# A change to a kernel

A Trainium2 kernel in Tile. Each change is traced through the code before it is run; then its result is given, and at the end why.

## The inputs

From the reference program:

~~~python
D_MODEL = 1024
BATCH = 1
SEQ = 2048
DEPTH = 1
HEAD_DIM = 64
MIX_WIDTH = D_MODEL
FOX_HEADS = (MIX_WIDTH // 2) // HEAD_DIM
SWA_Q_HEADS = (MIX_WIDTH // 2) // HEAD_DIM
SWA_KV_HEADS = 2
SWA_GROUP = SWA_Q_HEADS // SWA_KV_HEADS
WINDOW = 128
Q_BLOCK = 128
ROPE_THETA = 10000.0
RMS_EPS = 1e-6
FOX_W = FOX_HEADS * HEAD_DIM
SWA_W = SWA_Q_HEADS * HEAD_DIM
SWA_KV_W = SWA_KV_HEADS * HEAD_DIM
IN_SIZES = (FOX_W, FOX_W, FOX_W, FOX_HEADS, FOX_W, SWA_W, SWA_KV_W, SWA_KV_W, SWA_W)
IN_WIDTH = FOX_W * 4 + FOX_HEADS + SWA_W * 2 + SWA_KV_W * 2
kernel_name = "hybrid_fox_swa_sink_parallel_heads"
_drawn_inputs = setup_inputs
def setup_inputs(seed: int = 0) -> dict:
    key = jax.random.key(seed)
    ks = jax.random.split(key, 12)
    x = jax.random.normal(ks[0], (BATCH, SEQ, D_MODEL), jnp.float32)
    c = jax.random.normal(ks[1], (BATCH, D_MODEL), jnp.float32)
    positions = jnp.broadcast_to(jnp.arange(SEQ, dtype=jnp.int32)[None, :], (BATCH, SEQ))
    w_ada = jax.random.normal(ks[2], (DEPTH, D_MODEL, 3 * D_MODEL), jnp.float32) * (0.5 * D_MODEL ** -0.5)
    b_ada = jax.random.normal(ks[3], (DEPTH, 3 * D_MODEL), jnp.float32) * 0.02
    g_pre = 1.0 + 0.1 * jax.random.normal(ks[4], (DEPTH, D_MODEL), jnp.float32)
    w_in = jax.random.normal(ks[5], (DEPTH, D_MODEL, IN_WIDTH), jnp.float32) * D_MODEL ** -0.5
    b_fgate = jax.random.uniform(ks[6], (DEPTH, FOX_HEADS), jnp.float32, 1.0, 4.0)
    sinks = jax.random.normal(ks[7], (DEPTH, SWA_Q_HEADS), jnp.float32)
    w_out = jax.random.normal(ks[8], (DEPTH, MIX_WIDTH, D_MODEL), jnp.float32) * MIX_WIDTH ** -0.5
    g_post = 1.0 + 0.1 * jax.random.normal(ks[9], (DEPTH, D_MODEL), jnp.float32)
    return {"x": x, "c": c, "positions": positions, "w_ada": w_ada, "b_ada": b_ada,
            "g_pre": g_pre, "w_in": w_in, "b_fgate": b_fgate, "sinks": sinks,
            "w_out": w_out, "g_post": g_post}
def setup_inputs(seed=0):
    import zlib
    import numpy as np
    out = dict(_drawn_inputs(seed))
    spreads = {}
    factors = {'sinks': 8.0}
    for name, (base, spread) in spreads.items():
        noise = np.random.default_rng([zlib.crc32(name.encode()), seed]).standard_normal(out[name].shape)
        drawn = base * np.exp(spread * noise) if base else spread * noise
        out[name] = __import__('jax').numpy.asarray(drawn.astype(out[name].dtype))
    for name, factor in factors.items():
        out[name] = (out[name] * factor).astype(out[name].dtype)
    return out
~~~

## The kernel

This version passes the check below. Parts that the changes do not touch are left out, as marked.

~~~python
import math
from contextlib import ExitStack
import concourse.bass as bass
import concourse.tile as tile
from concourse import mybir
from concourse.bass_isa import ReduceOp
from concourse.masks import make_identity
from concourse._compat import with_exitstack
F32 = mybir.dt.float32
F16 = mybir.dt.float16
BF16 = mybir.dt.bfloat16
I32 = mybir.dt.int32
# ... lines 13 to 15 left out
P = 128
S = 2048
D = 1024
KT = D // P
NB = S // P
CH = 512
NCH = S // CH
# ... lines 23 to 26 left out
VB = P + 8
# ... lines 28 to 35 left out
def hybrid_layer(
    ctx: ExitStack,
# ... lines 38 to 51 left out
):
    nc = tc.nc
    V, A, G, PE, SP = nc.vector, nc.scalar, nc.gpsimd, nc.tensor, nc.sync
    xs, os_ = x[0], out[0]
    w_ada0, w_in0, w_out0 = w_ada[0], w_in[0], w_out[0]
    DRAM = bass.MemoryType.DRAM
    PSUM = bass.MemoryType.PSUM
    dram = ctx.enter_context(tc.tile_pool(name="dram", bufs=1, space=DRAM))
    bkx = ExitStack()
    ps_bk = bkx.enter_context(tc.tile_pool(name="ps_bk", bufs=1, space=PSUM, reuse_waits="tile"))
    psx = ExitStack()
    ps_x = psx.enter_context(tc.tile_pool(name="ps_x", bufs=5, space=PSUM, reuse_waits="tile"))
    const = ctx.enter_context(tc.tile_pool(name="const", bufs=1))
    small = ctx.enter_context(tc.tile_pool(name="small", bufs=4))
    o_d = [dram.tile([CH, D], F32, name=f"o_d{t}") for t in range(NCH)]
    z_d = dram.tile([KT, P, S], F32, name="z_d")
# ... lines 68 to 74 left out
    def rsqrt_mean(dst, ss, n):
        v = sm(n, "rs_v")
        V.tensor_scalar(v[:], ss, 1.0 / D, EPS, op0=ALU.mult, op1=ALU.add)
        y = sm(n, "rs_y")
        h = small.tile([P, n], I32, tag="rs_h", name="rs_h")
        V.tensor_scalar(h[:], v[:].bitcast(I32), 1, None, op0=ALU.logical_shift_right)
        V.tensor_scalar(y[:].bitcast(I32), h[:], -1, 0x5F3759DF, op0=ALU.mult, op1=ALU.add)
        V.tensor_scalar(v[:], v[:], -0.5, None, op0=ALU.mult)
        for it in range(3):
            t = sm(n, "rs_t")
            if n == 1:
                V.scalar_tensor_tensor(t[:], y[:], y[:], v[:], op0=ALU.mult, op1=ALU.mult)
            else:
                V.tensor_tensor(t[:], y[:], y[:], op=ALU.mult)
                V.tensor_tensor(t[:], t[:], v[:], op=ALU.mult)
            y2 = dst if it == 2 else sm(n, "rs_y")
            V.scalar_tensor_tensor(y2[:], t[:], 1.5, y[:], op0=ALU.add, op1=ALU.mult)
            y = y2
    def root_scale(dst, ss):
        h = small.tile([P, 1], I32, tag="rs_h", name="sc_h")
# ... lines 95 to 100 stand in the diff
    wpq = right.enter_context(tc.tile_pool(name="wpq", bufs=1, side="right"))
    mxp = right.enter_context(tc.tile_pool(name="mxp", bufs=3, side="right"))
    early = ExitStack()
    def early_pool(name, bufs):
        return early.enter_context(tc.tile_pool(name=name, bufs=bufs, side="right", reuse_waits="tile"))
    xin, hst, vbw = early_pool("xin", 4), early_pool("hst", 3), early_pool("vbw", 1)
# ... lines 107 to 113 stand in the diff
    wmx = const.tile([P, 32], F32, name="wmx")
    wmt = [const.tile([P, 32], F32, name=f"wmt{n}") for n in range(2)]
    V.memset(wmx[:], 0.0)
    Gp = const.tile([P, KT], F32, name="Gp")
    Shp = const.tile([P, KT], F32, name="Shp")
    ident = const.tile([P, P], F32, name="ident")
    identh = const.tile([P, P], F16, name="identh")
    lift = const.tile([P, 1], F32, name="lift")
    pfl = const.tile([P, 1], F32, name="pfl")
    csum = const.tile([P, 8, NB], F32, name="csum")
    dmask = const.tile([P, P], BF16, name="dmask")
    triu = const.tile([P, P], F32, name="triu")
    ones = const.tile([P, P], F32, name="ones")
    sil = const.tile([P, KT], F32, name="sil")
    kf = const.tile([P, 1], F32, name="kf")
    mxs = const.tile([P, 4], F32, name="mxs")
# ... lines 130 to 134 left out
    wsc = const.tile([P, KT], F32, name="wsc")
# ... lines 136 to 141 left out
    held, order_ = set(), [0, 1, 2]
# ... lines 143 to 155 left out
    def after(n, f):
        late.append([n, f])
# ... lines 158 to 165 left out
    def w_load(key, pieces, eng=None):
        width = VB if key == "vb" else P
        raw = (vbw if key == "vb" else wpool).tile([P, KT, width], F32, tag="wraw", name=f"wr_{key}")
        o = 0
        for col0, n in pieces:
            (eng or G).dma_start(raw[:, :, o:o + n], w_in0[:, col0:col0 + n].rearrange("(k p) n -> p k n", p=P))
            o += n
        wq[key] = [raw]
    def w_max(key):
# ... lines 175 to 178 left out
        def put():
            G.dma_start(md[:].rearrange("(b j) o -> b (j o)", b=4),
                    mt[:].rearrange("(b r) j -> b r j", b=4)[:, 0, :])
            wq[key].append(md)
        if lag[0]:
            after(lag[0], put)
        else:
            put()
    def w_back(key):
        mxr = mxp.tile([P, P], F32, tag="mxr", name="mxr")
        G.dma_start(mxr[:], wq[key].pop().rearrange("p o -> (p o)").partition_broadcast(P))
        wq[key].append(mxr)
    def w_scale(key):
        floor = key[:2] == "qk"
        raw, mxr = wq[key]
        if key in first:
# ... lines 195 to 205 left out
        wq[key] = [raw, pw, sw]
    def w_high(key):
        raw, pw, sw = wq[key]
        width = VB if key == "vb" else P
        pool = vbw if key == "vb" else wpq if key[0] in "qk" else wpool
        whl = pool.tile([P, 2, KT, width], F16, tag="whl", name=f"wh_{key}")
        A.activation(whl[:, 0], raw[:], AF.Identity, scale=sw[:])
        wq[key].append(whl)
    def w_low(key, part, parts=2):
        raw, pw, sw, whl = wq[key]
        ks = slice(KT * part // parts, KT * (part + 1) // parts)
        V.scalar_tensor_tensor(whl[:, 1, ks], raw[:, ks], sw[:], whl[:, 0, ks], op0=ALU.mult, op1=ALU.subtract)
        if part == parts - 1:
# ... lines 219 to 225 left out
    scl, isc, czs, kaps = {}, {}, {}, {}
    def col(name):
        return const.tile([P, 1], F32, name=name)
    def w_done(key):
        kind, j = key[:2], key[2:]
        pw = pws[key]
        if kind == "qk":
# ... lines 233 to 243 left out
        else:
            czs[key] = col(f"cz_{key}")
            V.tensor_scalar(czs[key][:], pw[:], pH[:], 2.0 ** -29, op0=ALU.mult, op1=ALU.mult)
            n = int(j) + (4 if kind == "zb" else 0)
            V.tensor_tensor(fac8[:, n:n + 1], kaps["vb" if kind == "zb" else f"va{j}"][:], czs[key][:], op=ALU.mult)
    def pieces(key):
# ... lines 250 to 252 left out
        if kind == "qk":
            return [(OFF_QA + j * 64, 64), (OFF_KA + j * 64, 64)]
        return [({"qb": OFF_QB, "kb": OFF_KB, "va": OFF_VA, "za": OFF_ZA, "zb": OFF_ZB}[kind] + j * P, P)]
    def proj_units(key, ci, evac):
        st_ = {}
        def unit(k):
            if k == 0:
                st_[0] = bank(True)
            whl, ps = wq[key], bk[st_[0]][:]
            for n, (a, b) in enumerate(((0, 0), (0, 1), (1, 0))):
                PE.matmul(ps, whl[:, a, k, :], hT[ci][:, b, k, :],
                          start=(k == 0 and n == 0), stop=(k == KT - 1 and n == 2))
            if k == KT - 1:
                evac(ps, lambda: release(st_[0]))
        return [lambda k=k: unit(k) for k in range(KT)]
    def value_units(key, ci, dst):
        st_ = {}
        def unit(n_):
            if n_ == 0:
                st_[0] = bank(True)
            whl, ps = wq[key], bk[st_[0]][:]
            u = n_ // 2
            for k in range(4 * (n_ % 2), 4 * (n_ % 2) + 4):
                for n, (a, b) in enumerate(((0, 0), (1, 0), (0, 1))):
                    PE.matmul(ps[:, u * P:(u + 1) * P], hT[ci][:, a, k, u * P:(u + 1) * P], whl[:, b, k, :],
                              start=(k == 0 and n == 0), stop=(k == KT - 1 and n == 2))
            if n_ == 7:
                hi, lo = dst()
                pv4 = ps.rearrange("p (t h d) -> p t h d", t=4, h=2)
                after(1, lambda: A.activation(hi, pv4, AF.Copy, scale=PS_SCALE))
                def low():
                    for h in range(2):
                        V.scalar_tensor_tensor(lo[:, :, h], pv4[:, :, h], PS_SCALE, hi[:, :, h],
                                               op0=ALU.mult, op1=ALU.subtract)
                    release(st_[0])
                after(2, low)
# ... lines 289 to 308 stand in the diff
        else:
            xt[t] = (xlate["pool"] if t >= 12 else xin).tile([P, D], F32, tag="xt", name=f"xt{t}")[:]
        SP.dma_start(xt[t], xs[t * P:(t + 1) * P, :])
    def squares(ci, us=range(4)):
        if ci not in rstd:
            rstd[ci] = sm(4, "ss"), sm(4, "rst")
        for u in us:
            junk = hst.tile([P, D], BF16, tag="junk", name="junk", bufs=1)
            A.activation(junk[:], xt[ci * 4 + u], AF.Square, accum_out=rstd[ci][0][:, u:u + 1])
    def root(ci):
        ss, rst = rstd[ci]
        rsqrt_mean(rst, ss[:], 4)
    def normal(ci, us=range(4)):
        for u in us:
            t, r = ci * 4 + u, rstd[ci][1][:, u:u + 1]
            if ci == 0 or (ci == 1 and u % 2):
                A.activation(xt[t], xt[t], AF.Copy, scale=r)
            else:
                V.tensor_scalar(xt[t], xt[t], r, None, op0=ALU.mult)
    def turn(ci, k):
        px = ps_x.tile([P, CH], F32, tag="x", name="px")
        for u in range(4):
            PE.transpose(px[:, u * P:(u + 1) * P], xt[ci * 4 + u][:, k * P:(k + 1) * P], ident[:])
        hf = hst.tile([P, CH], F32, tag="hf", name="hf")
        hi, lo = hT[ci][:, 0, k, :], hT[ci][:, 1, k, :]
        high = k % 2 == 0 if ci else k in (0, 4)
        def scaled():
            for dst in ([hi] if high else []) + [hf[:]]:
                A.activation(dst, px[:], AF.Identity, scale=Gp[:, k:k + 1], bias=Shp[:, k:k + 1])
        def split():
            if not high:
                V.tensor_copy(hi, hf[:])
            V.tensor_tensor(lo, hf[:], hi, op=ALU.subtract)
        return scaled, split
    def turn_x(ci, k):
        scaled, split = turn(ci, k)
        after(1, scaled)
        after(2, split)
    def spread(g):
        gr, gc = slice(32 * g, 32 * g + 32), slice(g * CH, (g + 1) * CH)
        for r in range(4):
            rr = slice(32 * r, 32 * r + 32)
            SP.dma_start(cosT[rr, gc], cs_[gr, :])
            SP.dma_start(sinT[rr, gc], (sp_ if r % 2 else sn_)[gr, :])
    start = ExitStack()
    st = start.enter_context(tc.tile_pool(name="start", bufs=1, reuse_waits="tile"))
    wad = start.enter_context(tc.tile_pool(name="wad", bufs=8, reuse_waits="tile"))
    with tc.manual_schedule():
        rows = st.tile([P, P], F32, name="rows")
        posi = st.tile([P, CH], I32, name="posi")
        ifr = st.tile([P, 1], F32, name="ifr")
        A.dma_start(ifr[:], inv_freq)
        for g in range(4):
            A.dma_start(posi[32 * g:32 * g + 32, :], positions[0, g * CH:(g + 1) * CH].partition_broadcast(32))
# ... lines 363 to 365 left out
        SP.dma_start(rows[0:8], c[0].rearrange("(k p) -> k p", p=P))
        SP.dma_start(rows[8:16], g_pre[0].rearrange("(k p) -> k p", p=P))
        SP.dma_start(rows[16:40], b_ada[0].rearrange("(k p) -> k p", p=P))
        wa = {}
        def load_ada(half, k):
            wa[half, k] = wad.tile([P, D], F32, tag="wa", name=f"wa{half}{k}")
            SP.dma_start(wa[half, k][:], w_ada0[k * P:(k + 1) * P, half * D:(half + 1) * D])
# ... lines 373 to 375 left out
        for key in first[:2]:
            w_load(key, pieces(key))
        G.dma_start(snk[:], sinks[0].partition_broadcast(P))
        G.dma_start(bfg[:], b_fgate[0].partition_broadcast(P))
        V.tensor_copy(identh[:], ident[:])
        PE.transpose(bk[0][:, :P], rows[:], ident[:])
        cols = st.tile([P, 40], F32, name="cols")
        V.tensor_copy(cols[:], bk[0][:, :40])
        th = st.tile([P, KT], F32, name="th")
        A.activation(th[:], cols[:, 0:8], AF.Tanh, scale=0.5)
        hc = st.tile([P, KT], F32, name="hc")
        V.tensor_scalar(hc[:], cols[:, 0:8], 0.5, None, op0=ALU.mult)
        V.scalar_tensor_tensor(sil[:], th[:], 1.0, hc[:], op0=ALU.add, op1=ALU.mult)
        silb = st.tile([P, KT, 32], F32, name="silb")
        V.tensor_copy(silb[:], sil[:].unsqueeze(2).broadcast_to([P, KT, 32]))
        sel = st.tile([P, P], F32, name="sel")
# ... lines 392 to 395 left out
        arow = [st.tile([P, D], F32, name=f"arow{n}") for n in range(2)]
# ... lines 397 to 402 left out
        def ada_row(half, n):
            A.activation(arow[half][:, n * CH:(n + 1) * CH], pm[half][n][:], AF.Copy)
# ... lines 405 to 412 left out
        zero = st.tile([P, 2 * P], F32, name="zero")
        V.memset(zero[:], 0.0)
        bm1 = st.tile([P, 2 * P], F32, name="bm1")
        G.affine_select(bm1[:], zero[:], [[-1, 2 * P]], ALU.is_ge, NEG, base=P, channel_multiplier=1)
        G.affine_select(bmask[:], bm1[:], [[1, 2 * P]], ALU.is_ge, NEG, base=-1, channel_multiplier=-1)
        dm32 = st.tile([P, P], F32, name="dm32")
        G.affine_select(dm32[:], zero[:, :P], [[-1, P]], ALU.is_ge, NEG, base=0, channel_multiplier=1)
        G.affine_select(triu[:], ones[:], [[1, P]], ALU.is_ge, 0.0, base=0, channel_multiplier=-1)
        ang = st.tile([P, CH], F32, name="ang")
        kh = st.tile([P, CH], F32, name="kh")
        kl = st.tile([P, CH], F32, name="kl")
# ... lines 424 to 430 left out
        V.tensor_tensor(kl[:], kl[:], kh[:], op=ALU.subtract)
        rest, parts = TWO_PI, []
        for _ in range(3):
            e = math.floor(math.log2(rest))
            q = 2.0 ** (e - 11)
            part = math.floor(rest / q) * q
            parts.append(part)
            rest -= part
        for part in parts:
            for kk in (kh, kl):
                V.scalar_tensor_tensor(ang[:], kk[:], -part, ang[:], op0=ALU.mult, op1=ALU.add)
# ... lines 442 to 446 left out
        A.activation(sp_[:], ang[:], AF.Sin)
        V.scalar_tensor_tensor(kh[:], ang[:], -1.0, ang[:], op0=ALU.mult, op1=ALU.max)
        V.tensor_scalar(kh[:], kh[:], -1.0, math.pi / 2, op0=ALU.mult, op1=ALU.add)
        A.activation(cs_[:], kh[:], AF.Sin)
        A.activation(sn_[:], sp_[:], AF.Copy, scale=-1.0)
        A.activation(dmask[:], dm32[:], AF.Copy)
        def col8(name):
            return st.tile([P, KT], F32, name=name)
# ... lines 455 to 458 left out
        w_load("zb0", pieces("zb0"), SP)
        for t in range(4, 8):
            load_x(t)
        w_load("zb1", pieces("zb1"), SP)
        for k in range(0, KT, 2):
            ada_two(1, k)
        mx3 = st.tile([P, 3], F32, name="mx3")
        for n, key in enumerate(first[:2]):
            V.tensor_reduce(mx3[:, n:n + 1], wq[key][0][:], axis=AX.XY, op=ALU.max, apply_absolute_value=True)
        def over_all(cols_, dst, name):
            n = cols_.shape[1]
            PE.transpose(bk[0][0:n, 0:P], cols_, ident[:])
            m = st.tile([n, 1], F32, name=f"m{name}")
            V.tensor_reduce(m[:], bk[0][0:n, 0:P], axis=AX.X, op=ALU.max)
            d = st.tile([n, n], F32, name=f"d{name}")
# ... lines 474 to 477 left out
        for n, key in enumerate(first[:2]):
# ... lines 479 to 494 left out
        pre = st.tile([P, 1], F32, name="pre")
# ... lines 496 to 505 left out
        rm = st.tile([P, 2], F32, name="rm")
# ... lines 507 to 509 left out
        rmx = st.tile([P, 1], F32, name="rmx")
# ... lines 511 to 518 left out
        bm = st.tile([P, 1], F32, name="bm")
# ... lines 520 to 522 left out
        ipH = st.tile([P, 1], F32, name="ipH")
# ... lines 524 to 542 left out
        for key in ("kb", "vb"):
# ... lines 544 to 547 left out
    def open_fox():
# ... lines 549 to 552 left out
        fxv = right.enter_context(tc.tile_pool(name="fxv", bufs=1, side="right", reuse_waits="tile"))
        vt = fx["vt"] = fxv.tile([P, NB, 8, VW], F16, name="vt")
        fx["lk"] = fxv.tile([P, 3, NB], F16, name="lk")
        fx["lq"] = [fxv.tile([P, 2, 4], F16, name=f"lq{n}") for n in range(2)]
        fx["cst"] = cst = fxv.tile([P, 2, XR], F16, name="cst")
# ... lines 558 to 565 left out
    def swa_pool(name, bufs, **kw):
        return swa.enter_context(tc.tile_pool(name=name, bufs=bufs, reuse_waits="tile", **kw))
    op_ = swa_pool("op", 3)
    onp = swa_pool("onp", 2)
    stp = swa_pool("stp", 2)
# ... lines 571 to 574 left out
    xlate["pool"] = xlx.enter_context(tc.tile_pool(name="xlate", bufs=4, reuse_waits="tile"))
    fl = fap.tile([P, NB, 8], F32, name="fl")
    kst = [kvp.tile([P, 2, S], F16, name=f"kst{g}") for g in range(2)]
    vb = kvp.tile([P, NB, 2, P], F16, name="vb")
    turn_lag = [0]
    def evac_rope(ci, finish, pool):
        cols_ = slice(ci * CH, (ci + 1) * CH)
        def evac(ps, free):
            qf = swt.tile([P, CH], F32, tag="qf", name="qf")
            qs = swt.tile([P, CH], F32, tag="qs", name="qs")
            qc = op_.tile([P, CH], F32, tag="tz", name="qc")
            stg = (pool or abp).tile([P, 2, CH], F16, tag="st", name="stb")
            def copy():
                A.activation(qf[:], ps, AF.Copy, scale=PS_SCALE)
                for r in range(4):
                    SP.dma_start(qs[32 * r:32 * r + 32, :], qf[32 * (r ^ 1):32 * (r ^ 1) + 32, :])
            def cos():
                V.scalar_tensor_tensor(qc[:], ps, PS_SCALE, cosT[:, cols_], op0=ALU.mult, op1=ALU.mult)
                free()
            def low():
                V.tensor_tensor(stg[:, 1, :], qc[:], stg[:, 0, :], op=ALU.subtract)
                finish(stg)
            after(1, copy)
            after(2, cos)
            d = turn_lag[0]
            after(5 + d, lambda: G.tensor_tensor(qs[:], qs[:], sinT[:, cols_], op=ALU.mult))
            after(6 + d, lambda: V.tensor_tensor(qc[:], qc[:], qs[:], op=ALU.add))
            after(7 + d, lambda: A.activation(stg[:, 0, :], qc[:], AF.Copy))
            after(8 + d, low)
        return evac
    def kb_units(ci):
        cols_ = slice(ci * CH, (ci + 1) * CH)
        def finish(stg):
            for g in range(2):
                for h in range(2):
                    SP.dma_start(kst[g][64 * h:64 * h + 64, :, cols_], stg[64 * g:64 * g + 64, :, :])
        return proj_units("kb", ci, evac_rope(ci, finish, stp))
    def vb_units(ci):
        st_ = {}
        def unit(n_):
# ... lines 615 to 618 left out
            ps = bk[st_[u // 2]][:, o:o + VB]
            for k in range(4 * (n_ % 2), 4 * (n_ % 2) + 4):
                for n, (a, b) in enumerate(((0, 0), (1, 0), (0, 1))):
                    PE.matmul(ps, hT[ci][:, a, k, u * P:(u + 1) * P], whl[:, b, k, :],
                              start=(k == 0 and n == 0), stop=(k == KT - 1 and n == 2))
            if n_ % 4 == 3:
                t0, n = 4 * ci + 2 * (u // 2), st_[u // 2]
                ps2 = bk[n][:, 0:2 * VB].rearrange("p (t c) -> p t c", t=2)
                def high():
                    for h in range(2):
                        A.activation(vb[:, t0:t0 + 2, h, 0:64], ps2[:, :, 64 * h:64 * h + 64], AF.Copy, scale=PS_SCALE)
                def low():
                    for h in range(2):
                        V.scalar_tensor_tensor(vb[:, t0:t0 + 2, h, 64:128], ps2[:, :, 64 * h:64 * h + 64], PS_SCALE,
                                               vb[:, t0:t0 + 2, h, 0:64], op0=ALU.mult, op1=ALU.subtract)
# ... lines 634 to 636 left out
                after(1, high)
                after(2, low)
        return [lambda n=n: unit(n) for n in range(8)]
    def gates():
# ... lines 641 to 644 left out
        def logs():
            A.activation(na, na, AF.Exp)
            A.activation(na, na, AF.Ln, bias=1.0)
# ... lines 648 to 670 left out
        after(1, logs)
        after(3, total)
        after(4, sums)
# ... lines 674 to 678 left out
    class Pair:
# ... lines 680 to 694 left out
        def maxima(self):
            key = f"qb{self.j}"
            snk2 = snk[:, 2 * self.j:2 * self.j + 2]
            self.sm_ = sws.tile([P, 2, 2, 2 * P + 1], F32, tag="ss", name="sm_")
            m = sm(4, "b_m")
            self.nb = sm(4, "b_nb")
            for e, (i, k0, nk) in enumerate(self.blocks):
                w = nk * P
                G.tensor_copy(self.sm_[:, e, :, w:w + 1], snk2.unsqueeze(2))
                for h in range(2):
                    V.tensor_tensor_reduce(self.sm_[:, e, h, :w], self.pss[:, h, e * 2 * P:e * 2 * P + w],
                                           bmask[:, 2 * P - w:], scale=scl[key][:], scalar=snk2[:, h:h + 1],
                                           op0=ALU.add, op1=ALU.max, accum_out=m[:, 2 * e + h:2 * e + h + 1])
                V.tensor_scalar(self.nb[:, 2 * e:2 * e + 2], m[:, 2 * e:2 * e + 2], -1.0, LIFT,
                                op0=ALU.mult, op1=ALU.add)
        def exps(self):
            self.rs = sm(4, "b_rs")
            for e, (i, k0, nk) in enumerate(self.blocks):
                for h in range(2):
                    p, c = self.sm_[:, e, h, :nk * P + 1], slice(2 * e + h, 2 * e + h + 1)
                    A.activation(p, p, AF.Exp, bias=self.nb[:, c], accum_out=self.rs[:, c])
        def split(self):
            n = self.nt * P
            m = 8 * self.j + self.i // 2
            part = [ring[(2 * m + a) % 3] for a in range(2)]
            self.ptt = ptp.tile([P, 2, 8, P], F16, tag="pt", name="ptb")
# ... lines 721 to 724 left out
            cuts = [(p, [t[:, at * P:at * P + k * p.shape[2]].rearrange("p (k c) -> p k c", k=k) for t in part])
                    for p, at, k in cuts]
            def high():
                for p, (hi, lo) in cuts:
                    A.activation(hi, p, AF.Copy)
                SP.dma_start_transpose(self.ptt[:, 0, 0:self.nt, :], part[0][:, 0:n])
            def low():
                for p, (hi, lo) in cuts:
                    V.tensor_tensor(lo, p, hi, op=ALU.subtract)
                SP.dma_start_transpose(self.ptt[:, 1, 0:self.nt, :], part[1][:, 0:n])
                self.rinv = sm(4, "b_ri")
                V.reciprocal(self.rinv[:], self.rs[:])
            after(1, high)
            after(2, low)
        def pv(self):
# ... lines 740 to 748 left out
            def out_():
                on = onp.tile([P, 2, P], F32, tag="on", name="on")
                V.tensor_tensor(on[:].rearrange("p e (h d) -> p (e h) d", h=2), po[:],
                                self.rinv[:].unsqueeze(2).broadcast_to([P, 4, 64]), op=ALU.mult)
                G.dma_start(o_d[i // 4][(i % 4) * P:(i % 4 + 2) * P, (4 + j) * P:(5 + j) * P]
                            .rearrange("(e p) c -> p e c", p=P), on[:])
            after(1, out_)
    pkeys, punits = [], []
    def add(key, us):
        if key not in pkeys and key not in ("kb", "vb"):
            at = len(punits) - (24 if key[:2] == "za" else 0)
            leads = (46, 36, 26, 15, 11, 8, 7, 5) if key[:2] in ("va", "zb") else (46, 36, 26, 14, 9, 6, 4, 3)
            fs = (lambda: w_load(key, pieces(key)), lambda: w_max(key), lambda: w_back(key), lambda: w_scale(key),
                  lambda: w_high(key), lambda: w_low(key, 0), lambda: w_low(key, 1), lambda: w_done(key))
            for n, f in enumerate(fs):
                if key == "zb0":
                    if n >= 3:
                        events.setdefault(n + 9, []).append(f)
                elif key == "zb1":
                    if n >= 3:
                        events.setdefault((18, 20, 22, 24, 25)[n - 3], []).append(f)
                else:
                    events.setdefault(max(at - leads[n], n), []).append(f)
        if key not in pkeys:
            pkeys.append(key)
        punits.extend(us)
    events = {}
    others = []
    for kind, j in (("zb", 0), ("zb", 1), ("va", 0), ("zb", 2), ("zb", 3), ("va", 1), ("va", 2)):
        key = f"{kind}{j}"
        others += [(key, va_units(j, ci) if kind == "va" else proj_units(key, ci, evac_z(4 + j, key, ci)))
                   for ci in range(NCH)]
# ... lines 781 to 797 left out
    for ci in range(NCH):
        n0 = len(punits)
        add("kb", kb_units(ci))
        add("vb", vb_units(ci))
        if ci < 3:
            add(*others[ci])
            add(*others[NCH + ci])
            mine, punits[n0:] = punits[n0:], []
            at_ = [14, 16, 18, 20, 22, 24, 26, 28] if ci else [17, 19, 21, 23, 25, 27, 29, 31]
            for n, u in enumerate(mine):
                punits.append(u)
                if n in at_:
                    punits.append(lambda ci=ci, k=at_.index(n): turn_x(ci + 1, k))
# ... lines 811 to 818 left out
    n0 = len(punits)
# ... lines 820 to 822 left out
    add(*others[NCH - 1])
    add("qb0", qb_units(0, 1))
    add(*others[2 * NCH - 1])
    N_PRO = len(punits)
    qbs = [(f"qb{c_ // 4}", qb_units(c_ // 4, c_ % 4)) for c_ in range(2, 16)]
    n_o = 2 * NCH
    for n, (key, us) in enumerate(qbs):
        add(key, us)
        lim = 2 * NCH + n + 1 if n + 1 < len(qbs) else len(others)
# ... lines 832 to 834 left out
    N_SWA = len(punits)
    for ci in range(2):
        add("va3", va_units(3, ci))
    def evac_qk(hd, ci):
        cols_ = slice(ci * CH, (ci + 1) * CH)
        def evac(ps, free):
            T = Ts[hd % 2]
            stg = stp.tile([P, 2, CH], F16, tag="st", name="stq")
            def lo():
                V.scalar_tensor_tensor(stg[:, 1, :], ps, PS_SCALE, stg[:, 0, :], op0=ALU.mult, op1=ALU.subtract)
                free()
                for n in range(2):
                    SP.dma_start(T[0:64, n, cols_], stg[0:64, 0, :])
                SP.dma_start(T[64:128, 3, cols_], stg[64:128, 0, :])
                SP.dma_start(T[0:64, 2:4, cols_], stg[64:128, :, :])
                SP.dma_start(T[64:128, 1, cols_], stg[0:64, 1, :])
            after(1, lambda: A.activation(stg[:, 0, :], ps, AF.Copy, scale=PS_SCALE))
            after(2, lo)
        return evac
    def qk_units(hd, ci):
        return proj_units(f"qk{hd}", ci, evac_qk(hd, ci))
    def za_units(hd, n):
        j, ci = hd // 2, 2 * (hd % 2) + n
        return proj_units(f"za{j}", ci, evac_z(j, f"za{j}", ci))
    for ci in range(NCH):
        add("qk0", qk_units(0, ci))
    N_QK0 = len(punits)
    for ci in range(2, NCH):
        add("va3", va_units(3, ci))
# ... lines 864 to 873 stand in the diff
        for _ in range(n):
            for f in events.pop(pos[0], []):
                f()
            punits[pos[0]]()
            pos[0] += 1
            if each:
                each()
    cnt = [0]
    def tick2():
        cnt[0] += 1
        if cnt[0] % 2 == 0:
            tick()
    swa_order = tc.manual_schedule()
    with swa_order:
        fill(N_PRO - 2, tick2)
        psx.close()
# ... lines 890 to 894 left out
        ring = [(stp if n < 2 else spp).tile([P, 2, CH], F16, tag="st", name=f"sp{n}")[:]
# ... lines 896 to 904 left out
        for n, wd in enumerate(windows):
            goal = base + (N_SWA - base) * (n + 1) // NW
            todo = goal - pos[0]
            part = [todo * (m + 1) // 4 - todo * m // 4 for m in range(4)]
# ... lines 909 to 911 left out
            fill(part[0])
            tick()
            fill(part[1])
# ... lines 915 to 920 left out
            fill(part[2])
            tick()
            fill(part[3])
# ... lines 924 to 938 left out
    def fox_pool(name, bufs, **kw):
        return fox.enter_context(tc.tile_pool(name=name, bufs=bufs, reuse_waits="tile", **kw))
# ... lines 941 to 945 left out
    foxl, foxo = ExitStack(), ExitStack()
    op_ = foxl.enter_context(tc.tile_pool(name="opa", bufs=2, reuse_waits="tile"))
    stp = foxl.enter_context(tc.tile_pool(name="stpa", bufs=3, reuse_waits="tile"))
    fxq = fox_pool("fxq", 1, side="right")
    gat = fox_pool("gat", 1, side="right")
# ... lines 951 to 954 left out
    def w_square(m):
        if m:
            t = wsq.pop(m - 1)[:]
            A.activation(t, t, AF.Square, accum_out=wss[:, m - 1:m])
        if m < 32:
            wsq[m] = wsp.tile([P, 2 * P], F32, tag="wsq", name="wsq")
            SP.dma_start(wsq[m][:], w_out0[m // 4 * P:(m // 4 + 1) * P, m % 4 * 2 * P:(m % 4 + 1) * 2 * P])
# ... lines 962 to 967 left out
    cmask = gat.tile([P, CH], BF16, name="cmask")
    fxs = ExitStack()
    fxp = fxs.enter_context(tc.tile_pool(name="fxp", bufs=3, side="right", reuse_waits="tile"))
    fxh = fxs.enter_context(tc.tile_pool(name="fxh", bufs=3, side="right", reuse_waits="tile"))
    gacc = gat.tile([P, D], F32, name="gacc")
    gw = {}
    def gate_load(k):
        gw[k] = gat.tile([P, D], F32, tag="gw", name=f"gw{k}")
        src = {KT: b_ada[0, 2 * D:3 * D].partition_broadcast(P), KT + 1: g_post[0].partition_broadcast(P)}
        G.dma_start(gw[k][:], src[k] if k in src else w_ada0[k * P:(k + 1) * P, 2 * D:3 * D])
    def gate_use(k):
        if k == 0:
            V.tensor_scalar(gacc[:], gw[k][:], sil[:, 0:1], None, op0=ALU.mult)
        elif k < KT:
            V.scalar_tensor_tensor(gacc[:], gw[k][:], sil[:, k:k + 1], gacc[:], op0=ALU.mult, op1=ALU.add)
        elif k == KT:
            for n in range(2):
                cc = slice(n * CH, (n + 1) * CH)
                pg = bk[bank()][:]
                PE.matmul(pg, ones[:], gacc[:, cc], start=True, stop=True)
                V.tensor_tensor(gw[k][:, cc], pg, gw[k][:, cc], op=ALU.add)
            V.tensor_copy(gacc[:], gw[k][:])
        else:
            V.tensor_tensor(gacc[:], gacc[:], gw[k][:], op=ALU.mult)
    def const_rows(n, slot):
        px = bk[bank()][:]
        PE.matmul(px[0:XR, 0:P], fx["cst"][:, slot // 2, :], identh[:], start=True, stop=True)
        for c_ in range(NCH):
            after(1, lambda c_=c_: A.activation(
                Ts[n][64:XR, slot, c_ * CH:(c_ + 1) * CH].rearrange("p (u q) -> p u q", u=4),
                px[64:XR, 0:P].unsqueeze(1).broadcast_to([XR - 64, 4, P]), AF.Copy))
    def ext_rows(cols, w, places):
        px = bk[bank()][:]
        PE.matmul(px[0:w, 0:P], cols, identh[:], start=True, stop=True)
        rw = fxr.tile([48, P], F16, tag="rw", name="rw")
        def put():
            A.activation(rw[0:w, :], px[0:w, 0:P], AF.Copy)
            for c0, n, dst in places:
                SP.dma_start(dst, rw[c0:c0 + n, :])
        after(1, put)
    vt, lk, lq = fx["vt"], fx["lk"], fx["lq"]
    Ts = [fxq.tile([P, 4, S], F16, name=f"T{n}") for n in range(2)]
    def key_limbs(hd):
        cv = sm(NB, "a_cv")
        V.tensor_scalar(cv[:], csum[:, hd, :], isc[f"qk{hd}"][:], None, op0=ALU.mult)
# ... lines 1013 to 1023 left out
    def max_units(hd, ci):
        T = Ts[hd % 2]
        def seg(u, pc):
# ... lines 1027 to 1036 left out
            else:
                V.tensor_tensor_reduce(mx[:, :w], mx[:, :w], cmask[:, CH - w:], scale=1.0, scalar=2 * NEG,
                                       op0=ALU.add, op1=ALU.max, accum_out=m3[:, u, pc:pc + 1])
# ... lines 1040 to 1058 left out
    class Step:
# ... lines 1060 to 1067 left out
        def scores(self):
            T, ci = Ts[self.hd % 2], self.ci
            self.st = ps_st.tile([P, 2 * CH], F32, tag="st", name="sta")
            for b, u0, o in self.blocks:
# ... lines 1072 to 1075 left out
                PE.matmul(self.st[:, o:o + w], T[:, 3, kb_], T[:, 1, qc], start=True, stop=False)
                PE.matmul(self.st[:, o:o + w], T[0:XR, 2, kb_], T[0:XR, 0, qc], start=False, stop=True)
        def exp32(self):
            self.p32 = fxp.tile([P, 2 * CH], F32, tag="p32", name="p32")
            A.activation(self.p32[:, :self.w], self.st[:, :self.w], AF.Exp, scale=scl[f"qk{self.hd}"][:], bias=lift[:])
            if self.blocks[0][0] >= 4 * self.ci:
                n = self.blocks[1][2]
                pd = self.p32[:, :2 * n].rearrange("p (b q) -> p b q", b=2)[:, :, :P]
                G.affine_select(pd, pd, [[0, 2], [1, P]], ALU.is_ge, 0.0, base=0, channel_multiplier=-1)
        def high(self):
            self.ph = fxh.tile([P, 2, 2 * CH], F16, tag="ph", name="pha")
            A.activation(self.ph[:, 0, :self.w], self.p32[:, :self.w], AF.Copy)
        def low(self):
            V.tensor_tensor(self.ph[:, 1, :self.w], self.p32[:, :self.w], self.ph[:, 0, :self.w], op=ALU.subtract)
        def pv(self):
# ... lines 1091 to 1102 left out
            if self.last:
                rinv = sm(4, "a_ri")
                V.reciprocal(rinv[:], po[:, :, 64])
                on = op_.tile([P, 4, 64], F32, tag="ona", name="ona")
                V.tensor_tensor(on[:], po[:, :, 0:64], rinv[:].unsqueeze(2).broadcast_to([P, 4, 64]), op=ALU.mult)
                SP.dma_start(o_d[self.ci][:, hd * 64:(hd + 1) * 64].rearrange("(u p) d -> p u d", p=P), on[:])
        po_ = {}
    steps = []
    for hd in range(8):
        for ci in range(NCH):
            bl = [[b, b + 1] for b in range(0, 4 * ci + 4, 2)]
            steps += [Step(hd, ci, b, n == 0, n == len(bl) - 1) for n, b in enumerate(bl)]
    NS = len(steps) // 8
    munits, ext = [], None
    for hd in range(8):
        for ci in range(NCH):
            us, ext2 = max_units(hd, ci)
# ... lines 1120 to 1126 stand in the diff
        nonlocal op_, stp
        foxl.close()
# ... lines 1129 to 1138 stand in the diff
        V.reciprocal(fm[:], fm[:])
        V.tensor_tensor(ysc[:], wrt[:], fm[:], op=ALU.mult)
        V.tensor_scalar(wsc[:], fac8[:], ysc[:], None, op0=ALU.mult)
# ... lines 1142 to 1155 stand in the diff
        def load(self):
            t = self.t
            rows_ = slice(t * P, (t + 1) * P)
            self.o = Ts[0][:, t % 2, :].bitcast(F32)
            SP.dma_start(self.o, o_d[t // 4][(t % 4) * P:(t % 4 + 1) * P, :])
            self.z = Ts[0][:, 2 + t % 2, :].bitcast(F32).rearrange("p (k n) -> p k n", k=KT)
            SP.dma_start(self.z, z_d[:, :, rows_].rearrange("k p n -> p k n"))
        def turn(self, lag):
            px = [bk[bank()][:].rearrange("p (k n) -> p k n", k=4) for _ in range(2)]
            for k in range(KT):
                PE.transpose(px[k // 4][:, k % 4, :], self.o[:, k * P:(k + 1) * P], ident[:])
            self.hl = wpool.tile([P, 2, KT, P], F16, tag=("whl", "wraw")[self.t % 2], name="oz")
            self.sc = sm(1, "w_pw")
            hi, lo = self.hl[:, 0], self.hl[:, 1]
            gs = sm(1, "w_mx")
            def gate():
                for h in range(2):
# ... lines 1173 to 1180 stand in the diff
                root_scale(self.sc[:], pg)
            after(1, gate)
            after(2, squares_)
            after(lag, scale_)
            after(lag + 1, lambda: A.activation(hi, self.z, AF.Copy, scale=self.sc[:]))
            after(lag + 2, lambda: V.scalar_tensor_tensor(lo, self.z, self.sc[:], hi, op0=ALU.mult, op1=ALU.subtract))
        def product(self, n, k):
            cc = slice(n * CH, (n + 1) * CH)
            if k == 0:
                self.b = bank(True)
                if n == 0:
                    self.ss = sm(2, "y_ss")
                else:
                    self.x = oio["x"]()
                    SP.dma_start(self.x[:], xs[self.t * P:(self.t + 1) * P, :])
            py, b = bk[self.b][:], self.b
            for m_, (i, j) in enumerate(((0, 0), (0, 1), (1, 0))):
                PE.matmul(py, self.hl[:, i, k, :], w_slot(8 * j + k)[:, cc],
                          start=(k == 0 and m_ == 0), stop=(k == KT - 1 and m_ == 2))
            if k < KT - 1:
                return
# ... lines 1202 to 1209 stand in the diff
            if n == 1:
                last = self.t == NB - 1
                after(2 if last else 4, self.root)
                after(2 if last else 7, self.store)
        def root(self):
            ss = self.ss
            inv = sm(1, "w_sw")
            V.tensor_tensor(inv[:], self.sc[:], ysc[:], op=ALU.mult)
            V.reciprocal(inv[:], inv[:])
            V.tensor_tensor(ss[:, 0:1], ss[:, 0:1], ss[:, 1:2], op=ALU.add)
            V.tensor_scalar(ss[:, 0:1], ss[:, 0:1], inv[:], inv[:], op0=ALU.mult, op1=ALU.mult)
            rst = sm(1, "y_rs")
            rsqrt_mean(rst, ss[:, 0:1], 1)
            V.tensor_tensor(rst[:], rst[:], inv[:], op=ALU.mult)
            self.rst = rst
        def store(self):
            y, rst = self.y, self.rst
            parts = 2 if self.t == NB - 1 else 1
            for n in range(parts):
                cc = slice(n * D // parts, (n + 1) * D // parts)
                V.scalar_tensor_tensor(y[:, cc], y[:, cc], rst[:], self.x[:, cc], op0=ALU.mult, op1=ALU.add)
                SP.dma_start(os_[self.t * P:(self.t + 1) * P, cc], y[:, cc])
# ... lines 1232 to 1246 left out
                outs[oloads[opos[0]]].load()
            ounits[opos[0]]()
            opos[0] += 1
            if each:
                each()
    with tc.manual_schedule():
        mi = 0
        V.memset(cmask[:], 0.0)
        V.tensor_copy(cmask[:, 3 * P:], dmask[:])
        for n in range(2):
            for slot in (2, 0):
                const_rows(n, slot)
                tick()
        fill(8, tick2)
        key_limbs(0)
# ... lines 1262 to 1268 stand in the diff
                mi += 1
            tick2()
# ... lines 1271 to 1277 stand in the diff
        w_acc = 0
        lag[0] = 4
# ... lines 1280 to 1287 stand in the diff
            todo = []
            nmn = m_goal - mi
            a = b = 0
            while a < npn or b < nmn:
                if b >= nmn or (a < npn and a * nmn <= b * npn):
                    todo.append(lambda: fil(1))
                    a += 1
                else:
                    todo.append(munits[mi + b])
# ... lines 1297 to 1303 stand in the diff
                    w_out_load(m)
            stp_.exp32()
            tick()
            if s:
                steps[s - 1].low()
            if hd == 7:
                for m in w_at.get(r, []):
                    w_out_split(m)
            for u in todo[:half]:
                u()
            stp_.high()
            if s + 1 < len(steps):
                steps[s + 1].scores()
            tick()
            if s >= PV_LAG:
# ... lines 1319 to 1325 stand in the diff
            if hd == 7 and r == 0:
                for m in w_at[2] + w_at[3]:
                    w_out_load(m)
            if hd == 7 and r in (4, 6):
                outs[r // 2 - 2].load()
            if hd == 7 and r in (6, 8):
                outs[r // 2 - 3].turn(4)
            if s % 4 == 1 and s // 4 <= 32:
                w_square(s // 4)
            if s == 136:
                w_root()
            if s % 8 == 2 and s // 8 < KT + 2:
                gate_load(s // 8)
            if s % 8 == 7 and s // 8 < KT + 2:
                gate_use(s // 8)
        assert pos[0] == len(punits) and mi == len(munits) and opos[0] == N_IN and not events
        tick()
        steps[-1].low()
        for n in range(PV_LAG, 0, -1):
# ... lines 1345 to 1351 left out
    foxo.close()
# ... lines 1353 to 1356 left out
_OUTS = [((1, S, D), "float32")]
# ... lines 1358 to 1379 left out
~~~

## The check

Each version is built for the chip and then run in the instruction-level simulator with its race detector on. The run must end, and the outputs must be finite and agree with the reference within bounds. A version can fail by a data race, a semaphore race, a deadlock, NaN or inf, wrong values, a read of memory that it has not written, or a refusal by the build. The simulator fills memory that was never written with NaN and refuses most reads of bytes that still belong to an earlier tile. Tile gives a tile its slot at its first write; tiles of one tag take their slots in the order in which the code first writes them, while other ready work may be reordered; a deadlock over slots is found when the kernel is built.

## Change 1, to the kernel above

~~~diff
--- before.py
+++ after.py
@@ -95,6 +95,7 @@
         V.tensor_scalar(h[:], ss.bitcast(I32), 1, None, op0=ALU.logical_shift_right)
         V.tensor_scalar(dst.bitcast(I32), h[:], -1, 0x5F3759DF + (15 << 23), op0=ALU.mult, op1=ALU.add)
     right = ExitStack()
+    hpb = ctx.enter_context(tc.tile_pool(name="hpb", bufs=1))
     hpx = ExitStack()
     hpool = hpx.enter_context(tc.tile_pool(name="hpool", bufs=1))
     wpool = right.enter_context(tc.tile_pool(name="wpool", bufs=2, side="right"))
@@ -107,7 +108,7 @@
     trig = early_pool("trig", 1)
     swx = ExitStack()
     swc = swx.enter_context(tc.tile_pool(name="swc", bufs=1))
-    hT = [hpool.tile([P, 2, KT, CH], F16, name=f"hT{i}") for i in range(NCH)]
+    hT = [(hpool if i < 2 else hpb).tile([P, 2, KT, CH], F16, name=f"hT{i}") for i in range(NCH)]
     cosT = swc.tile([P, S], F32, name="cosT")
     sinT = swc.tile([P, S], F32, name="sinT")
     pH = const.tile([P, 1], F32, name="pH")
@@ -289,20 +290,20 @@
         return [lambda n=n: unit(n) for n in range(8)]
     def evac_z(kt, key, ci):
         def evac(ps, free):
-            t = op_.tile([P, CH], F32, tag="tz", name="tz")
+            t = oio["z"][ci % 2] if "w" in oio else op_.tile([P, CH], F32, tag="tz", name="tz")[:]
             def mul():
-                V.scalar_tensor_tensor(t[:], t[:], 1.0, ps, op0=ALU.add, op1=ALU.mult)
+                V.scalar_tensor_tensor(t, t, 1.0, ps, op0=ALU.add, op1=ALU.mult)
                 free()
                 if lag[0]:
                     after(lag[0], store)
                 else:
                     store()
             def store():
-                G.dma_start(z_d[kt, :, ci * CH:(ci + 1) * CH], t[:])
-            after(1, lambda: A.activation(t[:], ps, AF.Tanh, scale=czs[key][:]))
+                G.dma_start(z_d[kt, :, ci * CH:(ci + 1) * CH], t)
+            after(1, lambda: A.activation(t, ps, AF.Tanh, scale=czs[key][:]))
             after(2, mul)
         return evac
-    xt, rstd, xlate = {}, {}, {}
+    xt, rstd, xlate, oio = {}, {}, {}, {}
     def load_x(t):
         if t // 4 == 1:
             xt[t] = hT[3][:, (t % 4) // 2, 4 * (t % 2):4 * (t % 2) + 4, :].rearrange("p k n -> p (k n)").bitcast(F32)
@@ -864,10 +865,10 @@
     N_V3 = len(punits)
     for hd in range(1, 9):
         for part in range(6):
-            if part in (3, 5):
-                add(f"za{(hd - 1) // 2}", za_units(hd - 1, (part - 3) // 2))
+            if part > 3:
+                add(f"za{(hd - 1) // 2}", za_units(hd - 1, part - 4))
             elif hd < 8:
-                add(f"qk{hd}", qk_units(hd, (0, 1, 2, 0, 3)[part]))
+                add(f"qk{hd}", qk_units(hd, part))
     windows = [Pair(j, i) for j in range(4) for i in range(0, NB, 2)]
     pos = [0]
     def fill(n, each=None):
@@ -1120,7 +1121,7 @@
             munits += us[:2] + ([ext] if ext else []) + us[2:]
             ext = ext2
     munits += [lambda: None, lambda: None, ext]
-    M_HEAD, M_LEAD, PV_LAG = 44, 26, 2
+    M_HEAD, M_LEAD, PV_LAG, P_LEAD, P_LAST = 44, 36, 2, 16, 16
     def w_slot(n):
         return oio["w"][:, n // KT, n % KT, :]
     def open_out():
@@ -1129,10 +1130,22 @@
         hpx.close()
         wo = foxo.enter_context(tc.tile_pool(name="wo", bufs=1, reuse_waits="tile"))
         op_ = foxo.enter_context(tc.tile_pool(name="opo", bufs=2, reuse_waits="tile"))
-        stp = foxo.enter_context(tc.tile_pool(name="stpo", bufs=6, reuse_waits="tile"))
-        oxy = foxo.enter_context(tc.tile_pool(name="oxy", bufs=2, reuse_waits="tile"))
-        oio["x"] = lambda: oxy.tile([P, D], F32, tag="xr", name="xr")
-        oio["y"] = lambda: oxy.tile([P, D], F32, tag="yg", name="yg")
+        stp = foxo.enter_context(tc.tile_pool(name="stpo", bufs=4, reuse_waits="tile"))
+        oxy = [hT[3][:, a, 4 * b:4 * b + 4, :].rearrange("p k n -> p (k n)").bitcast(F32)
+               for a in range(2) for b in range(2)]
+        def rotate(key, views):
+            n = [0]
+            def next_():
+                n[0] += 1
+                return views[n[0] % 2]
+            oio[key] = next_
+        gz = gat.tile([P, D], F32, tag="gw", name="gz")
+        oio["z"] = [gz[:, n * CH:(n + 1) * CH] for n in range(2)]
+        spare = hT[2][:].rearrange("p a k n -> p (a k n)")
+        oio["r"] = [spare[:, 2 * CH * n:2 * CH * (n + 1)].bitcast(F32) for n in range(6)]
+        oio["j"] = [spare[:, CH * a:CH * b].bitcast(BF16) for a, b in ((12, 14), (14, 15), (15, 16))]
+        rotate("x", oxy[:2])
+        rotate("y", oxy[2:])
         oio["w"] = wo.tile([P, 2, KT, D], F16, name="wohl")
         fm = sm(1, "w_p2")
         V.tensor_reduce(fm[:], fac8[:], axis=AX.X, op=ALU.max)
@@ -1142,14 +1155,13 @@
     w_raw = {}
     def w_out_load(m):
         k, cc = m % KT, slice((m // KT) * CH, (m // KT + 1) * CH)
-        w_raw[m] = stp.tile([P, CH], F32, tag="st", name=f"wo{m}")
-        SP.dma_start(w_raw[m][:], w_out0[k * P:(k + 1) * P, cc])
+        w_raw[m] = oio["r"][(m - 5) % 6] if m > 4 else stp.tile([P, CH], F32, tag="st", name=f"wo{m}")[:]
+        SP.dma_start(w_raw[m], w_out0[k * P:(k + 1) * P, cc])
     def w_out_split(m):
         k, cc = m % KT, slice((m // KT) * CH, (m // KT + 1) * CH)
         raw, hi = w_raw.pop(m), w_slot(k)[:, cc]
-        A.activation(hi, raw[:], AF.Copy, scale=wsc[:, k:k + 1])
-        V.scalar_tensor_tensor(w_slot(8 + k)[:, cc], raw[:], wsc[:, k:k + 1], hi, op0=ALU.mult, op1=ALU.subtract)
-    oio = {}
+        A.activation(hi, raw, AF.Copy, scale=wsc[:, k:k + 1])
+        V.scalar_tensor_tensor(w_slot(8 + k)[:, cc], raw, wsc[:, k:k + 1], hi, op0=ALU.mult, op1=ALU.subtract)
     class Out:
         def __init__(self, t):
             self.t = t
@@ -1173,8 +1185,7 @@
                     z = self.z[:, 4 * h:4 * h + 4, :]
                     V.tensor_tensor(z, px[h], z, op=ALU.mult)
             def squares_():
-                junk = stp.tile([P, KT, P], BF16, tag="st", name="zj")
-                A.activation(junk[:], self.z, AF.Square, accum_out=gs[:])
+                A.activation(oio["j"][0].rearrange("p (k n) -> p k n", k=KT), self.z, AF.Square, accum_out=gs[:])
             def scale_():
                 pg = bk[bank()][:, 0:1]
                 PE.matmul(pg, ones[:], gs[:], start=True, stop=True)
@@ -1202,8 +1213,7 @@
             def evac():
                 if n == 0:
                     self.y = oio["y"]()
-                junk = stp.tile([P, 2, CH], BF16, tag="st", name="yj")
-                A.activation(junk[:, 0, :], py, AF.Square, accum_out=self.ss[:, n:n + 1])
+                A.activation(oio["j"][1 + n], py, AF.Square, accum_out=self.ss[:, n:n + 1])
                 V.tensor_tensor(self.y[:, cc], py, gacc[:, cc], op=ALU.mult)
                 release(b)
             after(1, evac)
@@ -1262,7 +1272,7 @@
         key_rows(0)
         tick()
         while pos[0] < N_V3 or mi < M_LEAD:
-            if pos[0] < N_V3:
+            if pos[0] < N_V3 + P_LEAD:
                 fill(1)
             if mi < M_LEAD and pos[0] >= N_QK0 - 10:
                 munits[mi]()
@@ -1271,7 +1281,7 @@
         for _ in range(3):
             tick()
         steps[0].scores()
-        p0, p_tot = pos[0], len(punits) - pos[0]
+        p0, p_tot = N_V3, len(punits) - N_V3
         w_at = {2: [0], 3: [1], 4: [2], 5: [3], 6: [4], 8: [5], 10: [6], 11: [7], 12: [8], 13: [9], 14: [10],
                 15: [11, 12], 16: [13, 14], 17: [15]}
         w_all = sum(s.w for s in steps[:7 * NS])
@@ -1280,8 +1290,10 @@
         for s, stp_ in enumerate(steps):
             hd, r = divmod(s, NS)
             w_acc += stp_.w
-            npn = p0 + min(p_tot, 14 + p_tot * w_acc // w_all) - pos[0]
+            npn = p0 + P_LEAD + (p_tot - P_LEAD - P_LAST) * w_acc // w_all - pos[0]
             fil = fill
+            if hd == 7 and r < 8:
+                npn = len(punits) - P_LAST + P_LAST * (r + 1) // 8 - pos[0]
             if hd == 7 and r >= 8:
                 npn, fil = N_IN * max(r - 9, 0) // (NS - 10) - opos[0], ofill
             m_goal = min(len(munits), M_LEAD + int(round((s + 1) * M_HEAD / NS)))
@@ -1297,7 +1309,7 @@
                     b += 1
             mi = m_goal
             half = (len(todo) + 1) // 2
-            if r == 2 and hd + 1 < 8:
+            if r == 1 and hd + 1 < 8:
                 key_limbs(hd + 1)
             if hd == 7 and r:
                 for m in w_at.get(r + 3, []):
@@ -1319,7 +1331,7 @@
                 steps[s - PV_LAG].pv()
             for u in todo[half:]:
                 u()
-            if r == 3 and hd + 1 < 8:
+            if r == 2 and hd + 1 < 8:
                 key_rows(hd + 1)
             if hd == 7 and r == 0:
                 open_out()
~~~

### Trace

1. Diff, in order.
- A pool `hpb` (bufs=1, on `ctx`) is opened before `hpool`. `hT[2]` and `hT[3]` move into it, while `hT[0]` and `hT[1]` stay in `hpool`.
- `evac_z` takes `t` from `oio["z"][ci % 2]` once `"w" in oio`. `oio` is now created beside `xt`.
- The qk/za unit order becomes four qk then two za per head.
- `M_LEAD` goes from 26 to 36, with `P_LEAD = P_LAST = 16`.
- `open_out`: `stpo` goes from 6 to 4 buffers and the pool `oxy` becomes four views of `hT[3]`. `gz` uses tag `gw`. `hT[2]` supplies six raw slots and three junk slots.
- `w_out_load` and `w_out_split` use those views, and so do both junk writes.
- The pacing changes, with a special rule for head 7, r < 8. `key_limbs` moves to r 1 and `key_rows` to r 2.

2. Shapes. One hT tile is 2·8·512 F16 per partition, 16 KiB. Each `oxy` view is `[:, a, 4b:4b+4, :]`, 2048 F16, so 1024 F32 = D. The four views cover both halves without overlap. In `spare`, raw slot n covers 2·CH·n to 2·CH·(n+1), up to 12·CH. The junks cover 12–14, 14–15 and 15–16·CH. Slot 0 of `j` has 1024 BF16 = KT·P, and the others 512. All fit 16·CH, and the bitcasts keep or double the element size on even starts. ScalarE and VectorE on SBUF are legal here.

3. Are hT[0] and hT[1] still read after `hpx.close()`? Steps per head are 2+4+6+8 = 20 = NS. Units after `N_V3`: 7·48+16 = 352 = p_tot. At s = 139, `w_acc == w_all`, so the goal is 16+320 = 336, which is len−16. The last 16 units come from hd = 8: `za_units(7, 0)` and `(7, 1)`, with ci = 2·1+n = 2 and 3. They read hT[2] and hT[3] only. So the closed pool has no later reader, and the unit order closes this.

4. When do hT[2] and hT[3] get overwritten? Head 7 advances 2(r+1) units. Eight are done at r = 3, so hT[2] is finished, and sixteen at r = 7, so hT[3] is finished. The first write to hT[2] is raw m = 5, loaded at r+3 = 8, r = 5. The first `j[0]` write follows `turn` at r = 6. `product` units start only under `max(r - 9, 0)`, after r = 9, so the x and y views come later than the hT[3] reads. Writes follow reads in code order and share a tile, so they are tracked.

5. Raw ring by hand. m = 5..10 take slots 0..5. m = 11 and 12 load at r = 12 into slots 0 and 1; splits 5 and 6 ran at r = 8 and 10. m = 13 and 14 load at r = 13 into slots 2 and 3; splits 7 and 8 ran at r = 11 and 12. m = 15 loads at r = 14 into slot 4; split 9 ran at r = 13. No value is lost.
- m = 0..4 use `stpo`, whose four buffers hold at most three live: 0 and 1 at r 0, 2 at r 1, 3 after split 0 at r 2 or close to it.
- The worst case at r = 2 is the load of 3 beside 0, 1 and 2, which is four. m = 4 at r = 3 takes slot 0, already split in r = 2.

6. `gz` on tag `gw`. The last `gate_load` is at s = 74 and the last `gate_use` at s = 79. `open_out` is at s = 140, so the slot is free. The ci = 2 result goes to view 0 and ci = 3 to view 1, and each tanh writes before `mul` reads. The store follows on G.

7. The x and y rotation has two views each, the depth of the removed tags, and each reuse follows `store` of two tiles earlier in the same order. The DMA out of y is a tracked read. The next y write waits for it.

8. Is a tile from `opa` alive across `foxl.close()`? za3 ci = 1 ends in step 139, after that step's ticks. Tanh and mul come on the two ticks of 140, and the store four ticks later, in step 142. `open_out` and `w_out_load(0)` stand at the end of 140.
- A new `stpo` tile may therefore wait for a G store written later.
- That store needs only V's mul and G's queue ahead of it, the affine_select of step 141. That one needs exp32 of 141 and scores issued in 140.
- None of these needs an SP transfer behind `w_out_load(0)`, so no printed line closes a cycle. How the builder treats a late access to a closed pool is not shown.

9. Space. After `open_out`, `wo` is 2·8·1024·2 = 32 KiB, exactly the 32 KiB freed by `hpool`. `opo` (ona, 2 KiB) plus `stpo` (8 KiB) replaces `opa` (up to 6 KiB) and `stpa` (6 KiB). Before that the four hT tiles total the same 64 KiB.

10. Ts reuse. Does qk2 ci = 0 overwrite head 0 too soon? Unit 55 runs in step 17 and its write follows in step 18 or so. Head 0 then reads key blocks 12–15 and queries of ci = 3, not columns 0–511. ci = 1 ends at unit 63, after step 19 (goal 61). Safe.

11. Do the maxima of the late heads come too early? `M_HEAD` = 44 fits 40 segments plus 4 ext per head. Head 7 would then start at munit 307, in s = 123.
- The goal at s = 122 is 16+280 = 296, so qk7 ci = 0 ends there, with its DMAs on the second tick of 123.
- ci = 1 starts at munit 311, s = 125, while unit 303 runs in s = 126.
- By this count some maxima would be taken from head 5's columns. The segment lines and unit count are left out, so the count is inferred.
- Such a maximum would be only a per-row shift that cancels against column 64 in `rinv`. It harms only if the difference leaves F16's range beyond `lift`.

12. `key_limbs` r 1 and `key_rows` r 2 go ahead of head hd+1's first munit at r 3. Scores of head hd−1 are all issued before, so those rows are free.

13. Weighing. The new views of hT[2] and hT[3] are sound in size and order. The riskiest new access is raw slot 0 at r = 5, closed by the `16 * (r + 1) // 8` pacing. Two open risks remain: the early maxima of heads 6 and 7, with wrong values or inf if the shift is large, and the `opa` store after the close, with a slot deadlock. Neither is certain on the printed lines. The forecast is a pass, with moderate confidence.

Verdict before the run: it passes the check (chance of passing: 60 in 100).

### Result

The version passed the check. It also gave the right result on a Trainium2 chip.

## Why change 1 passed

A near version deadlocked:

~~~text
DeadlockException: Deadlock detected!
Tile yj_14695 (needed by I-14696, InstActivation from kernel.py::1213) is waiting for a slot of tag 'st' of pool 'stpo' (bufs=5); all of that tag's slots are held by wo11_14551, wo12_14553, wo13_14603, wo14_14605, wo15_14645.
If the tiles on a line above must be live at the same time, raise bufs= for their tag or give some of them another tag.
  line 1385, in kernel: with _tile.TileContext(nc) as tc:
~~~

From that version to this one (the hunks that bear on the fault; 3 others are left out):

~~~diff
--- before.py
+++ after.py
@@ -1131,6 +1131,6 @@
         wo = foxo.enter_context(tc.tile_pool(name="wo", bufs=1, reuse_waits="tile"))
         op_ = foxo.enter_context(tc.tile_pool(name="opo", bufs=2, reuse_waits="tile"))
-        stp = foxo.enter_context(tc.tile_pool(name="stpo", bufs=5, reuse_waits="tile"))
-        oxy = [hT[2][:, a, 4 * b:4 * b + 4, :].rearrange("p k n -> p (k n)").bitcast(F32)
+        stp = foxo.enter_context(tc.tile_pool(name="stpo", bufs=4, reuse_waits="tile"))
+        oxy = [hT[3][:, a, 4 * b:4 * b + 4, :].rearrange("p k n -> p (k n)").bitcast(F32)
                for a in range(2) for b in range(2)]
         def rotate(key, views):
@@ -1140,4 +1140,9 @@
                 return views[n[0] % 2]
             oio[key] = next_
+        gz = gat.tile([P, D], F32, tag="gw", name="gz")
+        oio["z"] = [gz[:, n * CH:(n + 1) * CH] for n in range(2)]
+        spare = hT[2][:].rearrange("p a k n -> p (a k n)")
+        oio["r"] = [spare[:, 2 * CH * n:2 * CH * (n + 1)].bitcast(F32) for n in range(6)]
+        oio["j"] = [spare[:, CH * a:CH * b].bitcast(BF16) for a, b in ((12, 14), (14, 15), (15, 16))]
         rotate("x", oxy[:2])
         rotate("y", oxy[2:])
@@ -1151,11 +1156,11 @@
     def w_out_load(m):
         k, cc = m % KT, slice((m // KT) * CH, (m // KT + 1) * CH)
-        w_raw[m] = stp.tile([P, CH], F32, tag="st", name=f"wo{m}")
-        SP.dma_start(w_raw[m][:], w_out0[k * P:(k + 1) * P, cc])
+        w_raw[m] = oio["r"][(m - 5) % 6] if m > 4 else stp.tile([P, CH], F32, tag="st", name=f"wo{m}")[:]
+        SP.dma_start(w_raw[m], w_out0[k * P:(k + 1) * P, cc])
     def w_out_split(m):
         k, cc = m % KT, slice((m // KT) * CH, (m // KT + 1) * CH)
         raw, hi = w_raw.pop(m), w_slot(k)[:, cc]
-        A.activation(hi, raw[:], AF.Copy, scale=wsc[:, k:k + 1])
-        V.scalar_tensor_tensor(w_slot(8 + k)[:, cc], raw[:], wsc[:, k:k + 1], hi, op0=ALU.mult, op1=ALU.subtract)
+        A.activation(hi, raw, AF.Copy, scale=wsc[:, k:k + 1])
+        V.scalar_tensor_tensor(w_slot(8 + k)[:, cc], raw, wsc[:, k:k + 1], hi, op0=ALU.mult, op1=ALU.subtract)
     class Out:
         def __init__(self, t):
@@ -1210,6 +1214,5 @@
                 if n == 0:
                     self.y = oio["y"]()
-                junk = stp.tile([P, 2, CH], BF16, tag="st", name="yj")
-                A.activation(junk[:, 0, :], py, AF.Square, accum_out=self.ss[:, n:n + 1])
+                A.activation(oio["j"][1 + n], py, AF.Square, accum_out=self.ss[:, n:n + 1])
                 V.tensor_tensor(self.y[:, cc], py, gacc[:, cc], op=ALU.mult)
                 release(b)
~~~

The easiest place to break is the end of head 7. `w_at` is read three steps ahead for loads: wo11 and wo12 load at r = 12, wo13 and wo14 at r = 13, wo15 at r = 14. `w_out_split` of 11 comes only at r = 15. So five raw tiles are live from the split of wo10 at r = 14 until r = 15.

The near version kept these tiles and the junk of `evac` in one tag, `st` of `stpo`, with bufs=5. The message names wo11 to wo15 as holders and yj as the waiter, needed by an activation. The message still names wo11 as a holder, so under the manual order that Square stands on ScalarE ahead of the split of wo11, whose own accesses must end to free a slot. The cycle closes at build. The deciding rule comes from the message and the code: a tag's slot frees only after its holder's last access, and that access stood behind the waiter.

Here the square writes `oio["j"][1 + n]`, a fixed part of hT[2] that needs no slot. Raw tiles above 4 use `oio["r"][(m - 5) % 6]`, and each reuse is coded after the split of the old value. `stpo` now serves only wo0 to wo4. Its peak is four, at r = 2 and again at r = 3, where wo4 is loaded after the split of wo0 and before that of wo1. The hT[2] bytes are free by then: its last projection unit is issued at r = 3, and wo5 loads at r = 5.

The trace in hindsight. The forecast was right. Steps 4 and 5 decided it: hT[2] is finished before wo5, and no raw slot loses a live value. They never set the junk beside five live raw tiles, the cycle that the near version met.

Step 5 is false in "hold at most three live": wo0, wo1, wo2 and wo3 are live together at r = 2 before the split of wo0, so four, as its own next line says.

Step 7 rests on left-out lines: `N_IN` and the tick pacing decide whether `store` precedes a view's reuse. Step 11 inferred the segment count. By that same count ci = 1 of head 7 starts at munit 312, not 311, since the pending `ext` of head 6 stands between `us[:2]` and `us[2:]` of ci = 0; the step, s = 125, stays the same. The pass settles that the `opa` store of step 8 makes no slot deadlock. It also shows that the maxima gave no failure on these inputs, not whether any was taken early.

To carry over. When junk or staging tiles share a tag with prefetched tiles under a manual order, count the prefetched tiles live at each new junk write and, where the live tiles already fill the tag's `bufs`, check that the use freeing one does not stand behind that write. When they move to views of a dead tile, check that its last read is issued before the first new write, and each view's last use before its reuse.
